# Feed-forward phase: new order of the row pairs, earlier stores of finished hidden blocks, in-place last weight sum, and the hand-over to the second matrix product

A Trainium2 kernel in Tile, reviewed for correctness before it was run.

## The reference

~~~python
import jax, jax.numpy as jnp
from jax import lax
import numpy as np
D_MODEL = 1024
BATCH = 1
SEQ = 1024
DEPTH = 1
N_MIXERS = 2
EPS = 1e-6
N_MEM = 256
MEM_HEADS = 4
MEM_HEAD_DIM = 64
MEM_WIDTH = MEM_HEADS * MEM_HEAD_DIM
MIX_WIDTH = D_MODEL - MEM_WIDTH
ML_HEADS = 4
ML_V_DIM = MIX_WIDTH // ML_HEADS
ML_QK_DIM = ML_V_DIM // 2
ML_CONV = 4
ML_CHUNK = 128
ML_IN_WIDTH = 2 * ML_HEADS * ML_QK_DIM + 2 * MIX_WIDTH + 2 * ML_HEADS + MEM_WIDTH
MLA_HEADS = 12
MLA_NOPE = 64
MLA_ROPE = 32
MLA_V = MIX_WIDTH // MLA_HEADS
MLA_Q_RANK = 384
MLA_KV_RANK = 256
MLA_IN_WIDTH = MLA_Q_RANK + MLA_KV_RANK + MLA_ROPE + MEM_WIDTH
ROPE_THETA = 10000.0
Q_BLOCK = 128
D_FF = 4 * D_MODEL
kernel_name = 'hybrid_mlstm_mla_memory_trunk'
F32 = jnp.float32
def rms_norm(x, g):
    xf = x.astype(F32)
    y = xf * lax.rsqrt(jnp.mean(xf * xf, axis=-1, keepdims=True) + EPS)
    return (y * g.astype(F32)).astype(x.dtype)
def squared_relu_mlp(h, w1, w2):
    return jnp.square(jax.nn.relu(h @ w1)) @ w2
def memory_cross_attention(q_mem, mem_k, mem_v):
    B, S, _ = q_mem.shape
    q = q_mem.reshape(B, S, MEM_HEADS, MEM_HEAD_DIM)
    s = jnp.einsum('bqhd,bmhd->bhqm', q, mem_k).astype(F32) * (MEM_HEAD_DIM ** -0.5)
    p = jax.nn.softmax(s, axis=-1).astype(mem_v.dtype)
    o = jnp.einsum('bhqm,bmhd->bqhd', p, mem_v)
    return o.reshape(B, S, MEM_WIDTH)
def causal_short_conv(x, w):
    K = w.shape[0]
    S = x.shape[1]
    xp = jnp.pad(x, ((0, 0), (K - 1, 0), (0, 0)))
    return sum(xp[:, j:j + S] * w[j] for j in range(K))
def mlstm_chunkwise(q, k, v, log_i, log_f):
    B, S, H, dk = q.shape
    dv = v.shape[-1]
    L = ML_CHUNK
    nc = S // L
    def chunks(t):
        t = t.astype(F32).reshape((B, nc, L) + t.shape[2:])
        return jnp.moveaxis(t, 1, 0).swapaxes(2, 3)
    causal = jnp.tril(jnp.ones((L, L), dtype=bool))
    def step(carry, inp):
        C, n, m = carry
        qc, kc, vc, ic, fc = inp
        b = jnp.cumsum(fc, axis=-1)
        log_w = jnp.where(causal, b[..., :, None] - b[..., None, :] + ic[..., None, :], -jnp.inf)
        log_inter = b + m[..., None]
        m_t = jnp.maximum(log_inter, jnp.max(log_w, axis=-1))
        w = jnp.exp(log_w - m_t[..., None])
        a_inter = jnp.exp(log_inter - m_t)
        s = jnp.einsum('bhjd,bhsd->bhjs', qc, kc) * w
        num = jnp.einsum('bhjs,bhsv->bhjv', s, vc) + a_inter[..., None] * jnp.einsum('bhjd,bhdv->bhjv', qc, C)
        den = jnp.sum(s, axis=-1) + a_inter * jnp.einsum('bhjd,bhd->bhj', qc, n)
        h = num / jnp.maximum(jnp.abs(den), jnp.exp(-m_t))[..., None]
        b_end = b[..., -1]
        log_u = b_end[..., None] - b + ic
        m_new = jnp.maximum(b_end + m, jnp.max(log_u, axis=-1))
        u = jnp.exp(log_u - m_new[..., None])
        decay = jnp.exp(b_end + m - m_new)
        uk = kc * u[..., None]
        C = decay[..., None, None] * C + jnp.einsum('bhsd,bhsv->bhdv', uk, vc)
        n = decay[..., None] * n + jnp.sum(uk, axis=2)
        return (C, n, m_new), h
    init = (jnp.zeros((B, H, dk, dv), F32), jnp.zeros((B, H, dk), F32), jnp.zeros((B, H), F32))
    _, hs = lax.scan(step, init, (chunks(q), chunks(k), chunks(v), chunks(log_i), chunks(log_f)))
    return jnp.moveaxis(hs.swapaxes(2, 3), 0, 1).reshape(B, S, H, dv)
def mlstm_mixer(h, mem_k, mem_v, w_in, b_igate, b_fgate, w_conv, w_hnorm, w_out):
    B, S, _ = h.shape
    qk_w = 2 * ML_HEADS * ML_QK_DIM
    cuts = [qk_w, qk_w + MIX_WIDTH, qk_w + 2 * MIX_WIDTH,
            qk_w + 2 * MIX_WIDTH + ML_HEADS, qk_w + 2 * MIX_WIDTH + 2 * ML_HEADS]
    qk, v, o_pre, i_pre, f_pre, q_mem = jnp.split(h @ w_in, cuts, axis=-1)
    qk = jax.nn.silu(causal_short_conv(qk, w_conv))
    q, k = jnp.split(qk, 2, axis=-1)
    q = q.reshape(B, S, ML_HEADS, ML_QK_DIM)
    k = k.reshape(B, S, ML_HEADS, ML_QK_DIM) * (ML_QK_DIM ** -0.5)
    v = v.reshape(B, S, ML_HEADS, ML_V_DIM)
    log_i = (i_pre + b_igate).astype(F32)
    log_f = jax.nn.log_sigmoid((f_pre + b_fgate).astype(F32))
    h_cell = mlstm_chunkwise(q, k, v, log_i, log_f).astype(h.dtype)
    h_cell = rms_norm(h_cell, w_hnorm)
    y_ml = h_cell.reshape(B, S, MIX_WIDTH) * jax.nn.sigmoid(o_pre)
    y_mem = memory_cross_attention(q_mem, mem_k, mem_v)
    return jnp.concatenate([y_ml, y_mem], axis=-1) @ w_out
def rope_cos_sin(positions):
    inv = ROPE_THETA ** (-jnp.arange(0, MLA_ROPE, 2, dtype=F32) / MLA_ROPE)
    ang = positions.astype(F32)[..., None] * inv
    return jnp.cos(ang), jnp.sin(ang)
def apply_rope(x, cos, sin):
    xf = x.astype(F32)
    x1, x2 = jnp.split(xf, 2, axis=-1)
    return jnp.concatenate([x1 * cos - x2 * sin, x2 * cos + x1 * sin], axis=-1).astype(x.dtype)
def mla_causal_attention(q_nope, q_rope, k_nope, k_rope, v):
    B, S, H, _ = q_nope.shape
    nb = S // Q_BLOCK
    scale = (MLA_NOPE + MLA_ROPE) ** -0.5
    k_pos = jnp.arange(S)
    def block(i):
        start = i * Q_BLOCK
        qn = lax.dynamic_slice_in_dim(q_nope, start, Q_BLOCK, axis=1)
        qr = lax.dynamic_slice_in_dim(q_rope, start, Q_BLOCK, axis=1)
        s = (jnp.einsum('bqhd,bkhd->bhqk', qn, k_nope)
             + jnp.einsum('bqhd,bkd->bhqk', qr, k_rope)).astype(F32) * scale
        q_pos = start + jnp.arange(Q_BLOCK)
        s = jnp.where(k_pos[None, :] <= q_pos[:, None], s, -jnp.inf)
        p = jax.nn.softmax(s, axis=-1).astype(v.dtype)
        return jnp.einsum('bhqk,bkhd->bqhd', p, v)
    out = lax.map(block, jnp.arange(nb))
    return jnp.moveaxis(out, 0, 1).reshape(B, S, H * MLA_V)
def mla_mixer(h, cos, sin, mem_k, mem_v, w_in, w_qnorm, w_uq, w_kvnorm, w_ukv, w_out):
    B, S, _ = h.shape
    cuts = [MLA_Q_RANK, MLA_Q_RANK + MLA_KV_RANK, MLA_Q_RANK + MLA_KV_RANK + MLA_ROPE]
    c_q, c_kv, k_rope, q_mem = jnp.split(h @ w_in, cuts, axis=-1)
    q = (rms_norm(c_q, w_qnorm) @ w_uq).reshape(B, S, MLA_HEADS, MLA_NOPE + MLA_ROPE)
    q_nope, q_rope = q[..., :MLA_NOPE], q[..., MLA_NOPE:]
    kv = (rms_norm(c_kv, w_kvnorm) @ w_ukv).reshape(B, S, MLA_HEADS, MLA_NOPE + MLA_V)
    k_nope, v = kv[..., :MLA_NOPE], kv[..., MLA_NOPE:]
    q_rope = apply_rope(q_rope, cos[:, :, None, :], sin[:, :, None, :])
    k_rope = apply_rope(k_rope, cos, sin)
    y_mla = mla_causal_attention(q_nope, q_rope, k_nope, k_rope, v)
    y_mem = memory_cross_attention(q_mem, mem_k, mem_v)
    return jnp.concatenate([y_mla, y_mem], axis=-1) @ w_out
def setup_inputs(seed: int = 0) -> dict:
    key = jax.random.key(seed)
    ks = jax.random.split(key, 32)
    def dense(k, fi, fo):
        return jax.random.normal(k, (fi, fo), F32) * (fi ** -0.5)
    def gain(k, *shape):
        return 1.0 + 0.02 * jax.random.normal(k, shape, F32)
    x = jax.random.normal(ks[0], (BATCH, SEQ, D_MODEL), F32)
    mem = jax.random.normal(ks[1], (BATCH, N_MEM, D_MODEL), F32)
    positions = (jax.random.randint(ks[2], (BATCH, 1), 0, 1024, dtype=jnp.int32)
                 + jnp.arange(SEQ, dtype=jnp.int32)[None, :])
    return {
        'x': x,
        'mem': mem,
        'positions': positions,
        'mem_norm': gain(ks[3], D_MODEL),
        'w_mem_kv': dense(ks[4], D_MODEL, 2 * MEM_WIDTH),
        'norm_mix0': gain(ks[5], D_MODEL),
        'w_in0': dense(ks[6], D_MODEL, ML_IN_WIDTH),
        'b_igate0': 0.1 * jax.random.normal(ks[7], (ML_HEADS,), F32),
        'b_fgate0': jnp.linspace(3.0, 6.0, ML_HEADS, dtype=F32) + 0.1 * jax.random.normal(ks[8], (ML_HEADS,), F32),
        'w_conv0': jax.random.normal(ks[9], (ML_CONV, 2 * ML_HEADS * ML_QK_DIM), F32) * (ML_CONV ** -0.5),
        'w_hnorm0': gain(ks[10], ML_HEADS, ML_V_DIM),
        'w_out0': dense(ks[11], D_MODEL, D_MODEL),
        'norm_ffn0': gain(ks[12], D_MODEL),
        'w_ff1_0': dense(ks[13], D_MODEL, D_FF),
        'w_ff2_0': dense(ks[14], D_FF, D_MODEL),
        'norm_mix1': gain(ks[15], D_MODEL),
        'w_in1': dense(ks[16], D_MODEL, MLA_IN_WIDTH),
        'w_qnorm1': gain(ks[17], MLA_Q_RANK),
        'w_uq1': dense(ks[18], MLA_Q_RANK, MLA_HEADS * (MLA_NOPE + MLA_ROPE)),
        'w_kvnorm1': gain(ks[19], MLA_KV_RANK),
        'w_ukv1': dense(ks[20], MLA_KV_RANK, MLA_HEADS * (MLA_NOPE + MLA_V)),
        'w_out1': dense(ks[21], D_MODEL, D_MODEL),
        'norm_ffn1': gain(ks[22], D_MODEL),
        'w_ff1_1': dense(ks[23], D_MODEL, D_FF),
        'w_ff2_1': dense(ks[24], D_FF, D_MODEL),
        'final_norm': gain(ks[25], D_MODEL),
    }
def reference(x, mem, positions, mem_norm, w_mem_kv,
              norm_mix0, w_in0, b_igate0, b_fgate0, w_conv0, w_hnorm0, w_out0,
              norm_ffn0, w_ff1_0, w_ff2_0,
              norm_mix1, w_in1, w_qnorm1, w_uq1, w_kvnorm1, w_ukv1, w_out1,
              norm_ffn1, w_ff1_1, w_ff2_1, final_norm):
    Bm = mem.shape[0]
    mem_k, mem_v = jnp.split(rms_norm(mem, mem_norm) @ w_mem_kv, 2, axis=-1)
    mem_k = mem_k.reshape(Bm, N_MEM, MEM_HEADS, MEM_HEAD_DIM)
    mem_v = mem_v.reshape(Bm, N_MEM, MEM_HEADS, MEM_HEAD_DIM)
    cos, sin = rope_cos_sin(positions)
    ffn_params = [(norm_ffn0, w_ff1_0, w_ff2_0), (norm_ffn1, w_ff1_1, w_ff2_1)]
    for layer in range(DEPTH):
        if layer % N_MIXERS == 0:
            x = x + mlstm_mixer(rms_norm(x, norm_mix0), mem_k, mem_v,
                                w_in0, b_igate0, b_fgate0, w_conv0, w_hnorm0, w_out0)
        else:
            x = x + mla_mixer(rms_norm(x, norm_mix1), cos, sin, mem_k, mem_v,
                              w_in1, w_qnorm1, w_uq1, w_kvnorm1, w_ukv1, w_out1)
        g, w1, w2 = ffn_params[layer]
        x = x + squared_relu_mlp(rms_norm(x, g), w1, w2)
    return rms_norm(x, final_norm)
_drawn_inputs = setup_inputs
def setup_inputs(seed=0):
    import zlib
    import numpy as np
    out = dict(_drawn_inputs(seed))
    spreads = {}
    factors = {'mem_norm': 8.0,
     'norm_mix0': 3.179,
     'b_igate0': 64.0,
     'w_hnorm0': 64.284,
     'norm_ffn0': 11.645,
     'final_norm': 22.371}
    for name, (base, spread) in spreads.items():
        noise = np.random.default_rng([zlib.crc32(name.encode()), seed]).standard_normal(out[name].shape)
        drawn = base * np.exp(spread * noise) if base else spread * noise
        out[name] = __import__('jax').numpy.asarray(drawn.astype(out[name].dtype))
    for name, factor in factors.items():
        out[name] = (out[name] * factor).astype(out[name].dtype)
    return out
~~~

## The kernel before

This version passed the check below.

Parts that the change does not touch are left out, as marked.

~~~python
from contextlib import ExitStack
import concourse.bass as bass
import concourse.tile as tile
from concourse import mybir
from concourse.masks import make_identity
from concourse._compat import with_exitstack
F32 = mybir.dt.float32
F32R = mybir.dt.float32r
AF = mybir.ActivationFunctionType
ALU = mybir.AluOpType
AX = mybir.AxisListType
P = 128
D = 1024
KB = D // P
S = 1024
HT = 512
TPH = HT // P
NMEM = 256
H = 4
DK = 96
DV = 192
VA = DV + 2
VCOL = 2 * DV + 4
DFF = 4096
NPAIR = DFF // (2 * P)
NCH = NPAIR // 2
EPS = 1e-6
SQK = 0.25 * DK ** -0.5
SMEM = 64 ** -0.5
@with_exitstack
def trunk_kernel(ctx, tc, a, out):
    nc = tc.nc
    V, A, G, T = nc.vector, nc.scalar, nc.gpsimd, nc.tensor
    const = ctx.enter_context(tc.tile_pool(name="const", bufs=1))
    wpool = ctx.enter_context(tc.tile_pool(name="w", bufs=1))
    qkx = ctx.enter_context(tc.tile_pool(name="qkx", bufs=2))
    cm = ctx.enter_context(tc.tile_pool(name="cm", bufs=2))
    psum = ctx.enter_context(tc.tile_pool(name="ps", bufs=8, space=bass.MemoryType.PSUM))
    dram = ctx.enter_context(tc.tile_pool(name="dr", bufs=2, space=bass.MemoryType.DRAM))
    def ps(name):
        return psum.tile([P, 512], F32, tag="ps", name=name)
    small = const.tile([P, 4 * KB + 32], F32, name="small")
    nc.scalar.dma_start(small[:, :4 * KB + 24], a["cols"])
    ones = const.tile([P, P], F32, name="ones")
    V.memset(ones, 1.0)
    spare = const.tile([P, 1], F32, name="spare")
# ... lines 47 to 50 left out
    ident = const.tile([P, P], F32, name="ident")
    make_identity(nc, ident)
    tri = const.tile([P, P], F32, name="tri")
    G.affine_select(tri, ones, pattern=[[1, P]], compare_op=ALU.is_ge, fill=0.0,
                    base=0, channel_multiplier=-1)
    last = cm.tile([P, P], F32, name="last", bufs=1)
    G.affine_select(last, ones, pattern=[[0, P]], compare_op=ALU.is_ge, fill=0.0,
                    base=-(P - 1), channel_multiplier=1)
    ones_r = cm.tile([P, P], F32R, name="ones_r", bufs=1)
    V.tensor_copy(ones_r, ones)
    mhalf = const.tile([P, 16], F32, name="mhalf")
# ... lines 62 to 64 left out
    gbias = const.tile([P, 2 * H], F32, name="gbias")
    xa = const.tile([P, 2, KB, HT], F32R, name="xa")
# ... lines 67 to 74 left out
    def load_w(src, n, name, pool=None, engine=G):
        raw = wpool.tile([P, 512], F32, tag="raw", name=f"r_{name}", bufs=4)
        nc.sync.dma_start(raw[:, :n], src)
        if pool:
            w = pool.tile([P, 2, 2, 512], F32R, tag="hb", name=f"w_{name}", bufs=10)
            w = w[:, :, 0]
        else:
            w = wpool.tile([P, 2, 512], F32R, tag="w", name=f"w_{name}", bufs=5)
# ... lines 83 to 86 left out
        return w
    def mm3(out, lh, ll, rh, rl, start, stop, goes_on=False, keep=lambda i: None):
        keep(T.matmul(out, lhsT=lh, rhs=rh, start=start, stop=False, skip_group_check=goes_on))
        keep(T.matmul(out, lhsT=lh, rhs=rl, start=False, stop=False, skip_group_check=goes_on))
# ... lines 91 to 97 left out
    def add_square(acc, src, first, nm):
# ... lines 99 to 101 left out
        else:
            sq = cm.tile([P, HT], F32, tag="tmp", name=f"sq_{nm}")
            A.activation(sq[:, :n], src, AF.Square)
            V.tensor_tensor(acc[:, :n], acc[:, :n], sq[:, :n], ALU.add)
    def rms(acc, n, nm, parts=None):
# ... lines 107 to 114 left out
        t = cm.tile([P, HT], F32, tag="tmp", name=f"rt_{nm}")
        V.transpose(t[:, :n], p[:, :n])
        c = cm.tile([P, 2, 16], F32, tag="rms_c", name=f"rc_{nm}")
# ... lines 118 to 120 left out
        r = cm.tile([P, HT], F32, tag="rms_r", name=f"rr_{nm}")
        V.transpose(r[:, :n], c[:, 1, :nb].unsqueeze(2).broadcast_to([P, nb, 32]))
        return r, c[:, 1, :]
    def fast_rms(sums, n, nm):
# ... lines 125 to 128 left out
        t = cm.tile([P, HT], F32, tag="tmp", name=f"rt_{nm}")
        V.transpose(t[:, :n], p[:, :n])
        c = cm.tile([P, 88], F32, tag="rms_o", name=f"rc_{nm}")[:, :48].rearrange("p (i b) -> p i b", i=3)
# ... lines 132 to 138 left out
        r = cm.tile([P, HT], F32, tag="rms_r", name=f"rr_{nm}")
        V.transpose(r[:, :n], y.unsqueeze(2).broadcast_to([P, nb, 32]))
        return r
    def rms_cols(c, n, nm):
        nt = n // P
        r = cm.tile([P, TPH], F32, tag="rms_k", name=f"rk_{nm}")
# ... lines 145 to 148 left out
    x1d = dram.tile([2, P, KB, HT], F32, tag="x1d", name="x1d", bufs=1)
    hd = dram.tile([NPAIR, P, 7, HT], F32, tag="hd", name="hd", bufs=1)
    later = []
    def wait(n):
        for _ in range(n):
            yield
    def run(dense, side=(), every=1, finish=True):
        side = iter(side)
        for i, _ in enumerate(dense):
# ... lines 158 to 168 left out
    mem = att.enter_context(tc.tile_pool(name="mem", bufs=1))
    at = att.enter_context(tc.tile_pool(name="at", bufs=1))
    kbd = mem.tile([P, 2, 2, 2 * NMEM], F32R, name="kbd")
    vmem = mem.tile([P, 2, 2, 2, 3, 64], F32R, name="vmem")
    halo = at.tile([P, 6, 3], F32, name="halo")
    whn = at.tile([P, H * DV], F32, name="whn")
    st = {}
    def load_x(h, k):
        raw = wpool.tile([P, HT], F32, tag="xr", name=f"x{h}{k}", bufs=2)
# ... lines 178 to 185 left out
    def conv(h, b, qk):
        d = b + b // 3
        raw = qk[:, d]
        acc = at.tile([P, HT], F32, tag="cacc", name=f"ca{h}{b}", bufs=2)
# ... lines 190 to 198 left out
        th = cm.tile([P, HT], F32, tag="tmp", name=f"ct{h}{b}")
# ... lines 200 to 203 left out
    def project_qk(h):
        qk = qkx.tile([P, 8, HT], F32, tag="qk", name=f"qk{h}")
        st["qk", h] = qk
        acc = cm.tile([P, HT], F32, tag="acc", name=f"acc{h}")
# ... lines 208 to 232 left out
    def project_v(h):
        gi = at.tile([P, H, TPH], F32, tag="gi", name=f"gi{h}")
        gf = at.tile([P, H, TPH], F32, tag="gf", name=f"gf{h}")
        vs = []
        for t in range(TPH):
            v = at.tile([P, H, VA], F32, tag="v", name=f"v{h}{t}", bufs=4)
# ... lines 239 to 259 left out
    def project_o(h, nxt=None):
        gs = [at.tile([P, H, DV], F32, tag="g", name=f"g{h}{t}", bufs=4) for t in range(TPH)]
        st["g", h] = gs
        after = []
        hr = at.tile([P, TPH], F32, tag="hr", name=f"hr{h}", bufs=2)
# ... lines 265 to 287 left out
    def project_qmem(h):
        qm = mem.tile([P, 2, 2, HT], F32R, tag="qm", name=f"qm{h}")
        st["qm", h] = qm
        for b in range(2):
# ... lines 292 to 300 left out
            t = at.tile([P, HT], F32, tag="cacc", name=f"qmt{h}{b}", bufs=2)
# ... lines 302 to 304 left out
    def memory_load():
        xm = qkx.tile([P, KB, 2, NMEM], F32R, tag="qk", name="xm")
        acc = cm.tile([P, HT], F32, tag="acc", name="accm")
        for k in range(KB):
            raw = wpool.tile([P, HT], F32, tag="xr", name=f"xm{k}", bufs=2)
# ... lines 310 to 314 left out
    def memory_kv():
        xm, acc = st["xm"]
        zero = at.tile([P, HT], F32, tag="cacc", name="zero", bufs=2)
# ... lines 318 to 332 left out
        for b, p in enumerate(pk):
            t = at.tile([P, HT], F32, tag="cacc", name=f"mkt{b}", bufs=2)
# ... lines 335 to 357 left out
        for t in range(2):
            s = at.tile([P, HT], F32, tag="cacc", name=f"mvt{t}", bufs=2)
# ... lines 360 to 364 left out
    def gates(h):
        n = H * TPH
        fl = lambda t: t.rearrange("p h c -> p (h c)")
        nt = lambda nm, bufs=1: at.tile([P, n], F32, tag=nm, name=f"{nm}{h}", bufs=bufs)
        f, ii = fl(st["gf", h]), fl(st["gi", h])
        e, u, l, a_c = nt("ge"), nt("gu"), nt("gl"), nt("ga", 2)
        bp, end = (at.tile([P, 2 * n], F32, tag=nm, name=f"{nm}{h}") for nm in ("gbp", "gend"))
# ... lines 372 to 375 left out
        A.activation(l, u, AF.Ln)
        V.scalar_tensor_tensor(u, u, -1.0, e, ALU.add, ALU.subtract)
        V.tensor_tensor(l, l, u, ALU.subtract)
        V.scalar_tensor_tensor(l, f, 0.0, l, ALU.min, ALU.subtract)
        yield from wait(3)
        p = ps(f"gb{h}")
        T.matmul(p[:, 0:n], lhsT=tri, rhs=l, start=True, stop=True)
        V.tensor_copy(b_s, p[:, 0:n])
        V.tensor_tensor(a_c, ii, b_s, ALU.subtract)
        yield from wait(2)
        pt = ps(f"ga{h}")
        T.transpose(pt[:n, :P], in_=a_c, identity=ident)
        aT = cm.tile([P, HT], F32, tag="tmp", name=f"gaT{h}")[:n, :2 * P].rearrange("p (i j) -> p i j", i=2)
        V.tensor_copy(aT[:, 0], pt[:n, :P])
        V.tensor_tensor_scan(aT[:, 1], aT[:, 0], aT[:, 0], -3.0e38, ALU.max, ALU.max)
        pd = dram.tile([n, P], F32, tag="pd", name=f"pd{h}")
        nc.sync.dma_start(pd, aT[:, 1])
        yield
        pn = ps(f"gp{h}")
        T.transpose(pn[:, :n], in_=aT[:, 1], identity=ident[:n, :n])
        V.tensor_copy(pnat, pn[:, :n])
        yield
        T.matmul(pn[:, n:3 * n], lhsT=last, rhs=bp, start=True, stop=True)
        V.tensor_copy(end, pn[:, n:3 * n])
        mp = at.tile([P, H, TPH + 1], F32, tag="mprev", name=f"mp{h}", bufs=2)
# ... lines 401 to 404 left out
        for i in range(H):
            V.tensor_tensor_scan(mp[:, i, 1:], pmax[:, i * TPH:(i + 1) * TPH], bend[:, i * TPH:(i + 1) * TPH],
                                 mp[:, i, 0:1], ALU.max, ALU.add)
        st["mp"] = mp
        v3 = lambda t: t.rearrange("p (h c) -> p h c", c=TPH)
        m0 = mp[:, :, :TPH]
        uu, dec, emn, mend = nt("guu", 2), nt("gdec", 2), nt("gemn", 2), nt("gme")
        V.tensor_tensor(v3(mend), m0, v3(pmax), ALU.max)
        V.tensor_tensor(uu, a_c, mend, ALU.subtract)
        A.activation(uu, uu, AF.Exp)
        V.tensor_tensor(v3(dec), m0, v3(mend), ALU.subtract)
        A.activation(dec, dec, AF.Exp)
        V.tensor_tensor(v3(emn), m0, v3(pnat), ALU.max)
        V.tensor_tensor(emn, emn, b_s, ALU.add)
        A.activation(emn, emn, AF.Exp, scale=-1.0)
        st["gt", h] = dict(a=v3(a_c), mp=mp, u=v3(uu), dec=v3(dec), emn=v3(emn), pd=pd)
        yield
    def mlstm_chunk(h, t):
        c = h * TPH + t
        tok = slice(t * P, (t + 1) * P)
        nm = f"{c}"
        qk, v, gt = st["qk", h], st["v", h][t], st["gt", h]
        m = at.tile([P, H, P], F32, tag="m", name=f"m{nm}", bufs=2)
        src = gt["pd"].rearrange("(h c) j -> c h j", c=TPH)[t]
        nc.sync.dma_start(m, src.unsqueeze(0).broadcast_to([P, H, P]))
        V.tensor_tensor(m, m, gt["mp"][:, :, t].unsqueeze(2).broadcast_to([P, H, P]), ALU.max)
        w = at.tile([P, H, P], F32, tag="wt", name=f"wt{nm}", bufs=2)
# ... lines 432 to 435 left out
        if c > 0:
            qa = m
            for i in range(H):
                A.activation(qa[:DK, i], m[:DK, i], AF.Exp, bias=gt["mp"][:DK, i, t:t + 1], scale=-1.0)
            V.scalar_tensor_tensor(qa[:DK], qk[:DK, 0:4, tok], SQK, qa[:DK], ALU.mult, ALU.mult)
        p_s = ps(f"s{nm}")
        for i in range(H):
            T.matmul(p_s[:, i * P:(i + 1) * P], lhsT=qk[:DK, 4 + i, tok], rhs=qk[:DK, i, tok], start=True, stop=True)
        V.scalar_tensor_tensor(w.rearrange("p h j -> p (h j)"), p_s, SQK, w.rearrange("p h j -> p (h j)"),
                               ALU.mult, ALU.mult)
        if c < 2 * TPH - 1:
            pk = ps(f"k{nm}")
            for i in range(H):
                T.transpose(pk[:, i * DK:(i + 1) * DK], in_=qk[:DK, 4 + i, tok], identity=ident[:DK, :DK])
            uk = at.tile([P, H, DK], F32, tag="uk", name=f"uk{nm}", bufs=2)
            V.tensor_tensor(uk, pk[:, :H * DK].rearrange("p (h d) -> p h d", d=DK),
                            gt["u"][:, :, t].unsqueeze(2).broadcast_to([P, H, DK]), ALU.mult)
        yield
        C = st.get("C")
        pn = [ps(f"n{nm}{j}") for j in range(2)]
        for i in range(H):
            o = pn[i // 2][:, (i % 2) * VA:(i % 2) * VA + DV + 1]
            T.matmul(o, lhsT=w[:, i], rhs=v[:, i, :DV + 1], start=True, stop=c == 0)
            if c > 0:
                T.matmul(o, lhsT=qa[:DK, i], rhs=C[:, i, :DV + 1], start=False, stop=True)
        if c < 2 * TPH - 1:
            pc = [ps(f"c{nm}{j}") for j in range(2)]
            C2 = at.tile([DK, H, VA], F32, tag="C", name=f"C{nm}", bufs=2)
            for i in range(H):
                o = pc[i // 2][:DK, (i % 2) * VA:(i % 2) * VA + DV + 1]
                T.matmul(o, lhsT=uk[:, i], rhs=v[:, i, :DV + 1], start=True, stop=True)
                if c == 0:
                    V.tensor_copy(C2[:, i, :DV + 1], o)
                else:
                    V.scalar_tensor_tensor(C2[:, i, :DV + 1], C[:, i, :DV + 1], gt["dec"][:DK, i, t:t + 1], o,
                                           ALU.mult, ALU.add)
            st["C"] = C2
        yield
        y, g = at.tile([P, H * DV], F32, tag="y", name=f"y{nm}", bufs=4), st["g", h][t]
        st["y", h, t] = y
        sc = at.tile([P, 5, H], F32, tag="sc", name=f"sc{nm}", bufs=2)
# ... lines 477 to 486 left out
        V.scalar_tensor_tensor(t1, ss, 1.0 / DV, t1, ALU.mult, ALU.mult)
        V.tensor_scalar(t1, t1, EPS, None, ALU.add)
        G.tensor_tensor(rs, t1, mhalf[:, :H], ALU.pow)
        V.scalar_tensor_tensor(col, rec, 0.5, rs, ALU.mult, ALU.mult)
# ... lines 491 to 493 left out
    def scores(h, t):
        c, tok, qm = h * TPH + t, slice(t * P, (t + 1) * P), st["qm", h]
        cst = at.tile([P, 3, H], F32, tag="cst", name=f"cst{c}", bufs=2)
        nmax, sm, rs = (cst[:, i] for i in range(3))
        prs = []
        for b in range(2):
            own = slice(2 * b, 2 * b + 2)
            p = ps(f"cs{c}{b}")
            mm3(p, qm[:, b, 0, tok], qm[:, b, 1, tok], kbd[:, b, 0], kbd[:, b, 1], True, True)
            pv = p.rearrange("p (e m) -> p e m", e=2)
            V.tensor_reduce(nmax[:, own], pv, AX.X, ALU.max)
            V.tensor_scalar(nmax[:, own], nmax[:, own], -SMEM, None, ALU.mult)
            pr = at.tile([P, 2, NMEM], F32, tag="pr", name=f"pr{c}{b}", bufs=2)
            for e in range(2):
# ... lines 508 to 511 left out
            for e in range(2):
                V.tensor_scalar(pr[:, e], pr[:, e], rs[:, 2 * b + e:2 * b + e + 1], None, ALU.mult)
            prs.append(pr)
        return prs
# ... lines 516 to 536 left out
    def tiles(h):
        st["ym", h] = at.tile([P, 2, HT], F32, tag="ym", name=f"ym{h}", bufs=2)
        pT = qkx.tile([P, 2 * H, 2, 2 * P], F32R, tag="qk", name=f"pT{h}")
# ... lines 540 to 557 left out
    def project_out(h, nxt=None):
        acc = cm.tile([P, HT], F32, tag="acc", name=f"facc{h}")
        st["facc", h] = acc
        for b in range(KB):
            res = wpool.tile([P, HT], F32, tag="xr", name=f"res{h}{b}", bufs=2)
            nc.sync.dma_start(res, a["xT"][h, :, b])
            p = ps(f"wo{h}{b}")
            for u in range(2):
                w = load_w(a["w_out"][b, u], 512, f"wo{h}{b}{u}")
                for kk in range(4):
                    k = 4 * u + kk
                    c = slice(kk * P, (kk + 1) * P)
                    mm3(p, w[:, 0, c], w[:, 1, c], xa[:, 0, k], xa[:, 1, k], k == 0, k == KB - 1)
                if b == KB - 1 and nxt:
                    for k in range(4 * u, 4 * u + 4):
                        nxt(k)
                if u == 0:
                    yield
            if b == 0:
                x1 = st["x1", h] = qkx.tile([P, KB, HT], F32, tag="qk", name=f"x1{h}")
            V.tensor_tensor(x1[:, b], p, res, ALU.add)
            if h and b == KB - 1:
                sq = st["last_sq"] = cm.tile([P, HT], F32, tag="tmp", name="sq_last")
                st["squared"] = A.activation(sq, x1[:, b], AF.Square).ins
            else:
                add_square(acc, x1[:, b], b == 0, f"f{h}{b}")
            if b % 2:
                nc.sync.dma_start(x1d[h, :, b - 1:b + 1], x1[:, b - 1:b + 1])
            yield
    chunks = lambda h: seq(*(mlstm_chunk(h, t) for t in range(TPH)))
    run(project_qk(0))
    nc.sync.dma_start(gbias, a["gbias"].partition_broadcast(P))
    nc.sync.dma_start(whn, a["whn"].partition_broadcast(P))
    run(project_v(0), memory_load())
    run(seq(memory_kv(), project_qmem(0)), seq(wait(4), gates(0)))
# ... lines 593 to 597 left out
    att.close()
    fp = ctx.enter_context(tc.tile_pool(name="ff", bufs=1))
    def right_tile(nm):
        return fp.tile([P, 2, 2, HT], F32R, tag="hb", name=nm, bufs=10)
    B11, B21, B22, T1, T2 = ([right_tile(f"{nm}_{k}") for k in range(2)] for nm in ("B11", "B21", "B22", "T1", "T2"))
    T3, T4 = ([xa[:, :, k:k + 2] for k in (b, b + 2)] for b in (0, 4))
    gain = lambda b: g_ffn[:, b:b + 1]
    ORDER = ("1", "2", "6", "5", "7", "4", "3")
    BEGUN = 6
    def w_parts(pool, srcs, nm, homes=None, on=None, both=None, on_v="36"):
        raw = {}
        def load(key):
            tag, bufs = ("xr", 2) if key == "22" else ("raw", 4)
            r = wpool.tile([P, 512], F32, tag=tag, name=f"r_{nm}{key}", bufs=bufs)
            nc.sync.dma_start(r, srcs[key])
            raw[key] = r
        if both is not None:
            r = pool.tile([P, 2, 512], F32, tag="hraw", name=f"r_{nm}", bufs=2)
            nc.sync.dma_start(r, both.rearrange("i p c -> p i c"))
            raw["11"], raw["21"] = r[:, 0], r[:, 1]
        for key in srcs:
            if key in raw:
                continue
            if not homes:
                load(key)
            elif key in homes:
                raw[key] = homes[key]
                nc.sync.dma_start(raw[key], srcs[key])
        sums, made = {}, {}
        def comb(key, x, y, op):
            t = pool.tile([P, 512], F32, tag="sum", name=f"{key}_{nm}", bufs=3)
            i = (on or G).tensor_tensor(t, x, y, op)
            if on:
                tc.keep_in_program_order(i)
            sums[key] = t
            return t
        def add_up():
            comb("S1", raw["21"], raw["22"], ALU.add)
            comb("S2", sums["S1"], raw["11"], ALU.subtract)
        if homes:
            add_up()
            comb("S3", raw["11"], raw["21"], ALU.subtract)
        def get(i):
            if i not in made:
                made[i] = make(i, on or lows)
            return made[i]
        lows = None
        def again(*keys):
            nonlocal lows
            lows = V
            for key in keys:
                load(key)
        get.again = again
        def make(i, lows):
            if i == "1":
                src = raw["11"]
            elif i == "2":
                src = raw["12"]
            elif i == "6":
                if "S2" not in sums:
                    add_up()
                src = sums["S2"]
            elif i == "5":
                src = sums["S1"]
            elif i == "7":
                src = sums.get("S3") or comb("S3", raw["11"], raw["21"], ALU.subtract)
            elif i == "4":
                src = raw["22"]
            else:
                src = comb("S4", raw["12"], sums["S2"], ALU.subtract)
            w = wpool.tile([P, 2, 512], F32R, tag="w", name=f"w{i}_{nm}", bufs=5)
            first_part_of(w[:, 0], src)
            engine = lows or (V if i in on_v else G)
            low = engine.tensor_tensor(w[:, 1], src, w[:, 0], ALU.subtract)
            if lows:
                tc.keep_in_program_order(low)
            return w
        return get
    def pair_parts(p, homes=None, on=None):
        return w_parts(fp, {f"{i + 1}{j + 1}": a["w_ff1"][2 * p + i, j] for i in range(2) for j in range(2)},
                       f"a{p}", homes, on, a["w_ff1"][2 * p:2 * p + 2, 0] if p > 1 else None,
                       "3645" if p < BEGUN else "36")
    x0, dense = st["x1", 0], project_out(1)
    hraw = [fp.tile([P, 2, HT], F32, tag="hraw", name=f"hs_{i}", bufs=2) for i in range(2)]
    for i, _ in enumerate(dense):
        if i == 4:
            r = rms(st["facc", 0], HT, "f0", [T2[0][:, i, 0] for i in range(2)])[0]
            tc.keep_in_program_order(A.preload_act_table_set("natural_log_exp_and_others"))
        if i >= 6 and i < 14:
            b = i - 6
            V.scalar_tensor_tensor(x0[:, b], x0[:, b], gain(b), r, ALU.mult, ALU.mult)
            t = (B11 if b < 4 else B21)[b % 4 // 2][:, :, b % 2]
            split(t[:, 0], t[:, 1], x0[:, b])
        if i == 8:
            a0 = pair_parts(0, {"21": hraw[1][:, 0], "22": hraw[1][:, 1], "11": hraw[0][:, 1]})
            a0.again()
    x1_ = st["x1", 1]
    def other_half():
        r = fast_rms([(ones, st["facc", 1]), (ones, st["last_sq"])], HT, "f1")
        keep = tc.keep_in_program_order
        def high(dst, b, src):
            A.activation(dst[b // 2][:, 0, b % 2], src, AF.Copy)
        def low(dst, b, src):
            keep(V.tensor_tensor(dst[b // 2][:, 1, b % 2], src, dst[b // 2][:, 0, b % 2], ALU.subtract))
        def norm(k):
            keep(V.scalar_tensor_tensor(x1_[:, k], x1_[:, k], gain(k), r, ALU.mult, ALU.mult))
        def t1(b):
            keep(V.tensor_tensor(x0[:, b], x1_[:, b], x0[:, b], ALU.subtract))
            high(T1, b, x0[:, b])
        norm(0)
# ... lines 708 to 712 left out
        for b in range(4):
# ... lines 714 to 717 left out
            yield
            keep(V.tensor_tensor(x0[:, b], x1_[:, b + 4], x0[:, b], ALU.subtract))
            high(T2, b, x0[:, b])
            yield
# ... lines 722 to 728 left out
        for b in range(4):
            keep(V.tensor_tensor(x1_[:, b], x1_[:, b + 4], x1_[:, b], ALU.subtract))
            high(T3, b, x1_[:, b])
            yield
# ... lines 733 to 737 left out
        for b in range(4):
            keep(V.tensor_tensor(x0[:, b + 4], x0[:, b + 4], x0[:, b], ALU.subtract))
            high(T4, b, x0[:, b + 4])
            high(B22, b, x1_[:, b + 4])
            yield
            if b:
                low(T4, b - 1, x0[:, b + 3])
                yield
        low(T4, 3, x0[:, 7])
        yield
        for b in range(4):
            low(B22, b, x1_[:, b + 4])
            yield
    right = {"1": B11, "2": B21, "6": T2, "5": T1, "7": T3, "4": T4, "3": B22}
    SLOT = {i: n for n, i in enumerate(ORDER)}
    def product1(bank, w, i, start):
        r = right[i]
        for k in range(4):
            c = slice(k * P, (k + 1) * P)
            mm3(bank, w[:, 0, c], w[:, 1, c], r[k // 2][:, 0, k % 2], r[k // 2][:, 1, k % 2],
                start and k == 0, k == 3, not start, tc.keep_in_program_order)
    def relu_square(dst, src):
        A.activation(dst, src, AF.Relu)
        A.activation(dst, dst, AF.Square)
    class Pair:
        pass
    def early():
        pairs = [Pair() for _ in range(BEGUN)]
        units, steps = {}, None
        def unit(u):
            if u < 2 * BEGUN:
                units[u] = load_w(a["w_ff1"][u // 2 * 2, u % 2], 512, f"e{u}", engine=G if u < 5 else V)
            elif u - 2 * BEGUN < 3:
                a0("657"[u - 2 * BEGUN])
        def sum_up(o):
            tc.keep_in_program_order(V.tensor_tensor(o.s0, o.s0, o.Y, ALU.add))
        for u in range(3):
            unit(u)
# ... lines 776 to 778 left out
        for j in range(2 * BEGUN):
            o = pairs[j // 2]
            if j % 2 == 0:
                o.p, o.X = j // 2, ps(f"fX{j // 2}")
                product1(o.X, units.pop(j), "1", True)
                if o.p:
                    tag = ("acc", "acc", "tmp", "tmp", "rms_r")[o.p - 1]
                    o.s0 = cm.tile([P, HT], F32, tag=tag, name=f"hs{o.p}")
                else:
                    o.s0 = hraw[0][:, 0]
                A.activation(o.s0, o.X, AF.Copy)
            else:
                o.Y = ps(f"fY{o.p}")
                if j == 1:
                    steps = other_half()
                    next(steps)
                    with tc.issue_after(st["sum_end"]):
                        product1(o.Y, units.pop(j), "2", True)
                else:
                    product1(o.Y, units.pop(j), "2", True)
            n = 4
            if j:
                unit(j + 4)
                n -= 1
            if j >= 2 and j % 2 == 0:
                sum_up(pairs[j // 2 - 1])
                n -= 1
            if j >= 2:
                for _ in range(n):
                    next(steps, None)
        return pairs, steps, sum_up
    def first_part(p):
        o = begun.get(p) or Pair()
        o.w = pair_parts(p, on=V if p == 1 else None) if p else a0
        if p not in begun:
            o.p, o.X, o.Y, o.Z = p, ps(f"fX{p}"), None, None
            product1(o.X, o.w("1"), "1", True)
        if p > 1:
            o.h = qkx.tile([P, 7, HT], F32, tag="qk", name=f"hq{p}")
            o.s = [o.h[:, SLOT[i]] for i in "173"]
        elif p:
            o.s = [None, hraw[1][:, 1], cm.tile([P, HT], F32, tag="rms_r", name="hs_1")]
        else:
            o.s = [None, hraw[0][:, 1], hraw[1][:, 0]]
        if p in begun:
            o.s[0] = o.s0
        else:
            A.activation(o.s[0], o.X, AF.Copy)
        return o
    def second_part(o):
        if o.p not in begun:
            o.Y = ps(f"fY{o.p}")
            product1(o.Y, o.w("2"), "2", True)
            V.tensor_tensor(o.s[0], o.s[0], o.Y, ALU.add)
            relu_square(o.s[0], o.s[0])
    def third_part(o):
        product1(o.X, o.w("6"), "6", False)
        A.activation(o.s[1], o.X, AF.Copy)
    def product5(o):
        o.Z = ps(f"fZ{o.p}")
        product1(o.Z, o.w("5"), "5", True)
    def product7(o):
        product1(o.X, o.w("7"), "7", False)
        A.activation(o.s[2], o.X, AF.Copy)
    def sixth_part(o):
        if o.p < 2:
            o.h = qkx.tile([P, 7, HT], F32, tag="qk", name=f"hq{o.p}")
        else:
            product7(o)
        h22 = o.h[:, SLOT["3"]]
        V.tensor_tensor(h22, o.s[2], o.Z, ALU.add)
        if o.p in begun:
            relu_square(o.h[:, SLOT["1"]], o.s[0])
        relu_square(h22, h22)
    def fourth_part(o):
        product1(o.X, o.w("4"), "4", False)
        h21 = o.h[:, SLOT["2"]]
        relu_square(h21, o.X)
    def fifth_part(o):
        product1(o.Z, o.w("3"), "3", False)
        h12 = o.h[:, SLOT["7"]]
        V.tensor_tensor(h12, o.s[1], o.Z, ALU.add)
        relu_square(h12, h12)
        if o.p < NPAIR - 2:
            h11, h21, t2, t1, _, t4, h22 = (o.h[:, n] for n in range(7))
            V.tensor_tensor(t1, h12, h11, ALU.subtract)
            V.tensor_tensor(h12, h22, h12, ALU.subtract)
            V.tensor_tensor(t2, h22, t1, ALU.subtract)
            V.tensor_tensor(t4, h21, t2, ALU.subtract)
            nc.sync.dma_start(hd[o.p], o.h)
        else:
            for n in (0, 1, 4, 6):
                nc.sync.dma_start(hd[o.p, :, n], o.h[:, n])
    begun, steps, sum_up = early()
    begun, old = {o.p: o for o in begun}, None
    def go_on(n):
        for _ in range(n):
            next(steps, None)
    for p in range(NPAIR):
        cur = first_part(p)
        if p == 0:
            cur.w.again("12", "22")
            third_part(cur)
            sum_up(begun[BEGUN - 1])
            go_on(4)
            product5(cur)
            go_on(2)
            product7(cur)
        elif p == 1:
            third_part(cur)
            go_on(1)
            product5(cur)
            go_on(3)
            product7(cur)
            go_on(4)
            sixth_part(old)
            fourth_part(old)
            go_on(4)
            sixth_part(cur)
            fifth_part(old)
        elif p in begun:
            third_part(cur)
            fourth_part(old)
            product5(cur)
            fifth_part(old)
            sixth_part(cur)
        else:
            fourth_part(old)
            second_part(cur)
            fifth_part(old)
            third_part(cur)
            product5(cur)
            sixth_part(cur)
        old = cur
    x1 = []
    def load_x1(h):
        x1.append(qkx.tile([P, KB, HT], F32, tag="qk", name=f"xo{h}"))
        for b in range(0, KB, 4):
            nc.sync.dma_start(x1[h][:, b:b + 2], x1d[h, :, b:b + 2])
        for b in range(2, KB, 4):
            nc.sync.dma_start(x1[h][:, b:b + 2], x1d[h, :, b:b + 2])
    def right_parts(c, n):
        raw = fp.tile([P, 2, HT], F32, tag="hraw", name=f"hr{c}{n}", bufs=2)
        nc.sync.dma_start(raw, hd[2 * c:2 * c + 2, :, n].rearrange("q p t -> p q t"))
        t = right_tile(f"hb{c}{n}")
        split(t[:, 0], t[:, 1], raw)
        return t
    def product2(banks, w, r, start):
        for e in range(2):
            for k in range(2):
                c = slice((2 * e + k) * P, (2 * e + k + 1) * P)
                mm3(banks[e], w[:, 0, c], w[:, 1, c], r[:, 0, k], r[:, 1, k], start and k == 0, k == 1, not start)
    def add_out(i, h, o, banks):
        for e in range(2):
            x = x1[h][:, 4 * i + o.ob + e]
            V.tensor_tensor(x, x, banks[e], ALU.add)
    def two(nm, o):
        return [ps(f"{nm}{o.c}{o.ob}{e}") for e in range(2)]
    def quarter_first(c, q, rights):
        o = Pair()
        o.c, o.ob, o.r = c, 2 * q, rights
        o.w = w_parts(fp, {f"{i + 1}{j + 1}": a["w_ff2"][c, q, i, j] for i in range(2) for j in range(2)}, f"b{c}{q}")
        o.X = two("gX", o)
        if "1" not in rights:
            rights["1"] = right_parts(c, SLOT["1"])
        product2(o.X, o.w("1"), rights["1"], True)
        add_out(0, 0, o, o.X)
        return o
    def step(o, i):
        if i not in o.r:
            o.r[i] = right_parts(o.c, SLOT[i])
        if i == "2":
            o.Y = two("gY", o)
            product2(o.Y, o.w(i), o.r[i], True)
            add_out(0, 0, o, o.Y)
        elif i == "6":
            product2(o.X, o.w(i), o.r[i], False)
            add_out(0, 1, o, o.X)
        elif i == "5":
            o.Z = two("gZ", o)
            product2(o.Z, o.w(i), o.r[i], True)
            add_out(1, 1, o, o.Z)
        elif i == "7":
            product2(o.X, o.w(i), o.r[i], False)
            add_out(1, 1, o, o.X)
        elif i == "4":
            product2(o.X, o.w(i), o.r[i], False)
            add_out(1, 0, o, o.X)
        else:
            product2(o.Z, o.w(i), o.r[i], False)
            add_out(0, 1, o, o.Z)
    last_pair, old = old, None
    queue.clear()
    for c in range(NCH - 1):
        rights = {}
        for q in range(2):
            if c == 0 and q == 0:
                rights["1"] = right_parts(c, SLOT["1"])
                load_x1(0)
            cur = quarter_first(c, q, rights)
            if c == 0 and q == 0:
                fourth_part(last_pair)
                rights["2"] = right_parts(c, SLOT["2"])
                fifth_part(last_pair)
                load_x1(1)
            if old:
                step(old, "4")
            step(cur, "2")
            if old:
                step(old, "3")
            for i in ("6", "5", "7"):
                step(cur, i)
            old = cur
    step(old, "4")
    step(old, "3")
    def last_chunk():
        c = NCH - 1
        hs = {(j, h): right_parts(c, n) for (j, h), n in
              {(0, 0): 0, (1, 0): 1, (0, 1): 4, (1, 1): 6}.items()}
        ws, waiting, outs, late = {}, None, [], []
        for h, t0, n in ((0, 0, HT), (1, 0, HT // 2), (1, HT // 2, HT // 2)):
            tok = slice(t0, t0 + n)
            acc = cm.tile([P, HT], F32, tag="acc", name=f"oacc{h}{t0}")
            for b in range(KB):
                i, q, e = b // 4, b // 2 % 2, b % 2
                if t0 == 0 and e == 0:
                    for j in range(2):
                        ws[b, j] = load_w(a["w_ff2"][c, q, i, j], 512, f"f2{b}{j}{h}",
                                          fp if h and b > 3 else None)
                p = ps(f"f2{b}{h}{t0}")
                for j in range(2):
                    w = ws[b - e, j]
                    for k in range(2):
                        cc = slice((2 * e + k) * P, (2 * e + k + 1) * P)
                        mm3(p[:, :n], w[:, 0, cc], w[:, 1, cc], hs[j, h][:, 0, k, tok], hs[j, h][:, 1, k, tok],
                            j == 0 and k == 0, j == 1 and k == 1)
                x = x1[h][:, b, tok]
                V.tensor_tensor(x, x, p[:, :n], ALU.add)
                if b < KB - 2 or t0 == 0:
                    add_square(acc, x, b == 0, f"o{h}{t0}{b}")
                else:
                    sq = fp.tile([P, HT], F32, tag="sum", name=f"sq_o{h}{t0}{b}", bufs=3)
                    A.activation(sq[:, :n], x, AF.Square)
                    late.append(sq)
                if waiting and b == 3:
                    outs.append(finish(*waiting))
            while outs:
                outs.pop()()
            if not late:
                late = fp.tile([P, 2, 2, HT], F32R, tag="hb", name=f"sum_o{h}{t0}", bufs=10)[:, 0]
# ... lines 1029 to 1033 left out
        finish(*waiting)()
    def finish(h, t0, n, sums):
        tok = slice(t0, t0 + n)
        r = fast_rms(sums, n, f"o{h}{t0}")
        on_pool = {(0, 0): range(KB), (1, 0): (0, 1, 3, 4, 5, 7), (1, HT // 2): (3, 7)}[h, t0]
        def write():
            for b in range(KB):
# ... lines 1041 to 1043 left out
                if b % 2:
                    nc.sync.dma_start(out[h, :, b - 1:b + 1, tok], x1[h][:, b - 1:b + 1, tok])
        return write
    last_chunk()
def _lay_out(i):
# ... lines 1049 to 1072 left out
    return {
# ... lines 1074 to 1085 left out
        "w_out": blocks(i["w_out0"]),
        "w_ff1": blocks(i["w_ff1_0"]),
        "w_ff2": c(i["w_ff2_0"].reshape(NCH, 2, 2, P, 2, 2, 2, P).transpose(0, 5, 4, 2, 3, 6, 1, 7)
                   .reshape(NCH, 2, 2, 2, P, 512)),
    }
def kernel(**inputs):
# ... lines 1092 to 1098 left out
    aps = {k: nc.dram_tensor(k, v.shape, mybir.dt.from_np(v.dtype), kind="ExternalInput").ap()
           for k, v in arrays.items()}
    out = nc.dram_tensor("out", (2, P, KB, HT), F32, kind="ExternalOutput").ap()
    with tile.TileContext(nc, schedule_with_timeline_sim=True) as tc:
        trunk_kernel(tc, aps, out)
    r = run_bass_kernel_spmd(nc, [arrays], core_ids=[0])
# ... lines 1105 to 1107 left out
~~~

## The change

The six pairs whose first products were computed early are now interleaved with pairs that start from nothing, through `ROW`, so that tensor-heavy and evacuation-heavy pairs alternate. Pair 6 comes third and borrows a free half of `hraw[0]` until a `qk` slot opens. Finished hidden blocks go to DRAM in parts as the pair proceeds instead of all at the end of the pair. `S4` overwrites `S2` to relieve the `sum` tag, and the first add and product "2" of the first quarter of the second product are queued behind the last work of the first.

~~~diff
--- before.py
+++ after.py
@@ -603,8 +603,9 @@
     T3, T4 = ([xa[:, :, k:k + 2] for k in (b, b + 2)] for b in (0, 4))
     gain = lambda b: g_ffn[:, b:b + 1]
     ORDER = ("1", "2", "6", "5", "7", "4", "3")
     BEGUN = 6
+    ROW = [0, 1, 6, 2, 7, 3, 8, 4, 9, 5, *range(10, NPAIR)]
     def w_parts(pool, srcs, nm, homes=None, on=None, both=None, on_v="36"):
         raw = {}
         def load(key):
             tag, bufs = ("xr", 2) if key == "22" else ("raw", 4)
@@ -623,10 +624,10 @@
             elif key in homes:
                 raw[key] = homes[key]
                 nc.sync.dma_start(raw[key], srcs[key])
         sums, made = {}, {}
-        def comb(key, x, y, op):
-            t = pool.tile([P, 512], F32, tag="sum", name=f"{key}_{nm}", bufs=3)
+        def comb(key, x, y, op, t=None):
+            t = pool.tile([P, 512], F32, tag="sum", name=f"{key}_{nm}", bufs=3) if t is None else t
             i = (on or G).tensor_tensor(t, x, y, op)
             if on:
                 tc.keep_in_program_order(i)
             sums[key] = t
@@ -663,9 +664,9 @@
                 src = sums.get("S3") or comb("S3", raw["11"], raw["21"], ALU.subtract)
             elif i == "4":
                 src = raw["22"]
             else:
-                src = comb("S4", raw["12"], sums["S2"], ALU.subtract)
+                src = comb("S4", raw["12"], sums["S2"], ALU.subtract, sums["S2"])
             w = wpool.tile([P, 2, 512], F32R, tag="w", name=f"w{i}_{nm}", bufs=5)
             first_part_of(w[:, 0], src)
             engine = lows or (V if i in on_v else G)
             low = engine.tensor_tensor(w[:, 1], src, w[:, 0], ALU.subtract)
@@ -674,9 +675,9 @@
             return w
         return get
     def pair_parts(p, homes=None, on=None):
         return w_parts(fp, {f"{i + 1}{j + 1}": a["w_ff1"][2 * p + i, j] for i in range(2) for j in range(2)},
-                       f"a{p}", homes, on, a["w_ff1"][2 * p:2 * p + 2, 0] if p > 1 else None,
+                       f"a{p}", homes, on, a["w_ff1"][2 * p:2 * p + 2, 0] if p not in ROW[:3] else None,
                        "3645" if p < BEGUN else "36")
     x0, dense = st["x1", 0], project_out(1)
     hraw = [fp.tile([P, 2, HT], F32, tag="hraw", name=f"hs_{i}", bufs=2) for i in range(2)]
     for i, _ in enumerate(dense):
@@ -749,14 +750,17 @@
             low(B22, b, x1_[:, b + 4])
             yield
     right = {"1": B11, "2": B21, "6": T2, "5": T1, "7": T3, "4": T4, "3": B22}
     SLOT = {i: n for n, i in enumerate(ORDER)}
+    def keep_order(i):
+        tc.keep_in_program_order(i)
+        st["last_product"] = i.ins
     def product1(bank, w, i, start):
         r = right[i]
         for k in range(4):
             c = slice(k * P, (k + 1) * P)
             mm3(bank, w[:, 0, c], w[:, 1, c], r[k // 2][:, 0, k % 2], r[k // 2][:, 1, k % 2],
-                start and k == 0, k == 3, not start, tc.keep_in_program_order)
+                start and k == 0, k == 3, not start, keep_order)
     def relu_square(dst, src):
         A.activation(dst, src, AF.Relu)
         A.activation(dst, dst, AF.Square)
     class Pair:
@@ -812,28 +816,36 @@
         o.w = pair_parts(p, on=V if p == 1 else None) if p else a0
         if p not in begun:
             o.p, o.X, o.Y, o.Z = p, ps(f"fX{p}"), None, None
             product1(o.X, o.w("1"), "1", True)
-        if p > 1:
-            o.h = qkx.tile([P, 7, HT], F32, tag="qk", name=f"hq{p}")
-            o.s = [o.h[:, SLOT[i]] for i in "173"]
-        elif p:
+        if p == 0:
+            o.s = [None, hraw[0][:, 1], hraw[1][:, 0]]
+        elif p == 1:
             o.s = [None, hraw[1][:, 1], cm.tile([P, HT], F32, tag="rms_r", name="hs_1")]
-        else:
-            o.s = [None, hraw[0][:, 1], hraw[1][:, 0]]
+        elif p == ROW[2]:
+            o.s = [hraw[0][:, 0], None, None]
+        else:
+            home(o)
         if p in begun:
             o.s[0] = o.s0
         else:
             A.activation(o.s[0], o.X, AF.Copy)
         return o
+    def home(o):
+        o.h = qkx.tile([P, 7, HT], F32, tag="qk", name=f"hq{o.p}")
+        o.s = [o.h[:, SLOT[i]] for i in "173"]
     def second_part(o):
-        if o.p not in begun:
-            o.Y = ps(f"fY{o.p}")
-            product1(o.Y, o.w("2"), "2", True)
-            V.tensor_tensor(o.s[0], o.s[0], o.Y, ALU.add)
+        o.Y = ps(f"fY{o.p}")
+        product1(o.Y, o.w("2"), "2", True)
+        V.tensor_tensor(o.s[0], o.s[0], o.Y, ALU.add)
+        if o.p != ROW[2]:
             relu_square(o.s[0], o.s[0])
     def third_part(o):
         product1(o.X, o.w("6"), "6", False)
+        if o.p == ROW[2]:
+            s0 = o.s[0]
+            home(o)
+            relu_square(o.s[0], s0)
         A.activation(o.s[1], o.X, AF.Copy)
     def product5(o):
         o.Z = ps(f"fZ{o.p}")
         product1(o.Z, o.w("5"), "5", True)
@@ -849,33 +861,35 @@
         V.tensor_tensor(h22, o.s[2], o.Z, ALU.add)
         if o.p in begun:
             relu_square(o.h[:, SLOT["1"]], o.s[0])
         relu_square(h22, h22)
+        for n in (0, 6):
+            nc.sync.dma_start(hd[o.p, :, n], o.h[:, n])
     def fourth_part(o):
         product1(o.X, o.w("4"), "4", False)
         h21 = o.h[:, SLOT["2"]]
         relu_square(h21, o.X)
+        nc.sync.dma_start(hd[o.p, :, 1], o.h[:, 1])
     def fifth_part(o):
         product1(o.Z, o.w("3"), "3", False)
         h12 = o.h[:, SLOT["7"]]
-        V.tensor_tensor(h12, o.s[1], o.Z, ALU.add)
+        st["h12"] = V.tensor_tensor(h12, o.s[1], o.Z, ALU.add).ins
         relu_square(h12, h12)
         if o.p < NPAIR - 2:
             h11, h21, t2, t1, _, t4, h22 = (o.h[:, n] for n in range(7))
             V.tensor_tensor(t1, h12, h11, ALU.subtract)
             V.tensor_tensor(h12, h22, h12, ALU.subtract)
             V.tensor_tensor(t2, h22, t1, ALU.subtract)
             V.tensor_tensor(t4, h21, t2, ALU.subtract)
-            nc.sync.dma_start(hd[o.p], o.h)
-        else:
-            for n in (0, 1, 4, 6):
-                nc.sync.dma_start(hd[o.p, :, n], o.h[:, n])
+            nc.sync.dma_start(hd[o.p, :, 2:6], o.h[:, 2:6])
+        else:
+            nc.sync.dma_start(hd[o.p, :, 4], o.h[:, 4])
     begun, steps, sum_up = early()
     begun, old = {o.p: o for o in begun}, None
     def go_on(n):
         for _ in range(n):
             next(steps, None)
-    for p in range(NPAIR):
+    for p in ROW:
         cur = first_part(p)
         if p == 0:
             cur.w.again("12", "22")
             third_part(cur)
@@ -892,18 +906,20 @@
             product7(cur)
             go_on(4)
             sixth_part(old)
             fourth_part(old)
-            go_on(4)
-            sixth_part(cur)
-            fifth_part(old)
+            first = old
         elif p in begun:
             third_part(cur)
             fourth_part(old)
+            fifth_part(old)
             product5(cur)
-            fifth_part(old)
             sixth_part(cur)
         else:
+            if p == ROW[2]:
+                go_on(4)
+                sixth_part(old)
+                fifth_part(first)
             fourth_part(old)
             second_part(cur)
             fifth_part(old)
             third_part(cur)
@@ -941,9 +957,8 @@
         o.X = two("gX", o)
         if "1" not in rights:
             rights["1"] = right_parts(c, SLOT["1"])
         product2(o.X, o.w("1"), rights["1"], True)
-        add_out(0, 0, o, o.X)
         return o
     def step(o, i):
         if i not in o.r:
             o.r[i] = right_parts(o.c, SLOT[i])
@@ -977,14 +992,21 @@
                 load_x1(0)
             cur = quarter_first(c, q, rights)
             if c == 0 and q == 0:
                 fourth_part(last_pair)
-                rights["2"] = right_parts(c, SLOT["2"])
                 fifth_part(last_pair)
                 load_x1(1)
+                rights["2"] = right_parts(c, SLOT["2"])
+                with tc.issue_after(st["h12"]):
+                    add_out(0, 0, cur, cur.X)
+                with tc.issue_after(st["last_product"]):
+                    step(cur, "2")
+            else:
+                add_out(0, 0, cur, cur.X)
             if old:
                 step(old, "4")
-            step(cur, "2")
+            if c or q:
+                step(cur, "2")
             if old:
                 step(old, "3")
             for i in ("6", "5", "7"):
                 step(cur, i)
~~~

## The check

The check is the build for the chip, then a run in the instruction-level simulator with its race detector on. The run must end, and the outputs must be finite and agree with the reference within bounds. The ways it can end:

A. it passes
B. a data race: two accesses to the same memory (SBUF, PSUM or DRAM) that nothing orders, a PSUM bank conflict among them
C. a semaphore race: a wait that different increments can meet, or an increment or clear that is not ordered with a wait and can change what the wait sees
D. deadlock or hang: instructions wait on each other for ever, whether the build finds the cycle, the simulator stops, or the run times out
E. NaN or inf turns up in an output or on the way
F. wrong values: finite, but they differ from the reference by more than the check allows
G. a read of memory that was never written or still holds another tile's data, or an access out of bounds
H. the build refuses the kernel: no space, an operand or instruction that the hardware rules do not allow, or a check of the builder such as low-precision accumulation
I. the chip stops the program with an error

## The review, before the run

**PSUM banks (8).** After `early()`, X0–X5 are live, and Z0 and Z1 make eight. X6 is the next bank. It is first written in `first_part(6)`, after `fourth_part(0)` has drained X0 through `relu_square(h21, o.X)`. Y6 comes after `fifth_part(first)` frees Z0 and `fourth_part(1)` frees X1. Z6 comes after `fifth_part(1)` frees Z1. At p=2, X6 and Z6 are both drained before `product5(cur)`. Later iterations hold at most seven. At the hand-over X15, Z15 and two gX banks are live, and gY follows. No cycle.

**`qk` slots (2).** The first-write order is x0, x1_, hq0, hq1, hq6, hq2, hq7 and so on.
- hq1 needs x1_ released. The last `go_on(4)` moved, but it still precedes `sixth_part(old)` for pair 1.
- hq6 is first written in `third_part(6)`, after `fifth_part(first)` issued hq0's last store.
- hq2 is first written in `third_part(2)`, after `fifth_part(1)`.
- hq7 is written already in `first_part(7)`, and `fifth_part(6)` ran at p=2.

**`hraw`.** Pair 6 copies X6 into `hraw[0][:, 0]`, pair 0's old `s0`. Its last reader there is `relu_square(o.h[:, SLOT["1"]], o.s[0])` in `sixth_part(0)`, earlier in the program and on the same tile, so the dependency is tracked. Pair 0's `s[1]` is the other half and stays intact. `p not in ROW[:3]` stops pair 6 from taking an `hraw` tile. Pair 2 takes the first one, after `third_part(6)` and `fifth_part(1)` have finished with both.

**`raw` (4) and `xr` (2).** This is the tightest count. When pair 6 loads, a0 holds "12" and a1 holds "11", "12" and "21". S3 of pair 1 frees two of these, so a6 "11" and "12" get slots. a6 "21" waits for `S4` of pair 0 in `fifth_part(first)`. That step needs only a0's own data, and `w("6")`, which reads a6 "21", comes later still. a6 "22" takes the `xr` slot freed by w4 of pair 0. No wait closes on itself.

**`sum` (3).** S2 of the old pair plus S1 and S2 of the current pair make three. With `fifth_part(old)` now before `product5(cur)`, a separate S4 tile would have been a fourth. Writing into `sums["S2"]` avoids that. The only other reader of S2 is `w("6")`, made and cached earlier, and the write after those reads is ordered. An in-place elementwise subtract with matching indices is safe.

**`w` (5).** Each `w` is created in the order in which the tensor engine consumes it, and `keep_order` keeps that order.

**Products.** `fifth_part(0)` needs B22 complete, and its lows still come from the last `go_on(4)` before it. Each pair keeps X as 1, 6, 7, 4 and Z as 5, 3, with every copy between its two accumulations. `fourth_part(1)` follows `sixth_part(1)`, so `o.h` exists.

**Early stores.** Slots 0 and 6 are final at the end of `sixth_part`: slot 0 comes from `second_part`, `third_part(6)` or `sixth_part`. Slot 1 is final in `fourth_part`. `fifth_part` writes only slots 2–5 and then stores `2:6`. Together these are all seven slots for pairs 0–13. Pairs 14 and 15 store 0, 6, 1 and 4, which are exactly what `last_chunk` reads.

**Hand-over.** `quarter_first` no longer adds X. Both branches call `add_out(0, 0, cur, cur.X)` once, and `step(cur, "2")` runs once through `if c or q`. X is read before product "6" continues in it. `issue_after(st["h12"])` and `issue_after(st["last_product"])` point back to earlier Vector and Tensor instructions, so the edges by themselves, slots and banks aside, add no cycle.

**Names and shapes.** `home` and `first` are bound before use. `hd[o.p, :, 2:6]` matches `o.h[:, 2:6]`. No new SBUF is allocated.

**Numerics.** The arithmetic and the order of the adds are unchanged.

The place that deserves the least trust is the p = 6 iteration, where `raw`, `sum`, `qk`, `hraw` and PSUM are all near full at once. Counted slot by slot, each wait points to earlier work or to work that does not depend on the waiter.

Chances: A 0.87, B 0.02, C 0.01, D 0.05, E 0.01, F 0.02, G 0.01, H 0.01, I 0.00.

Forecast: A.

## The result

The version passed the check.

## An earlier try

An earlier version of this change deadlocked:

~~~text
DeadlockException: Deadlock detected!
Tile r_a812_5331 (needed by I-5332, InstDMACopy from kernel.py::613) is waiting for a slot of tag 'raw' of pool 'w' (bufs=4); all of that tag's slots are held by r_a212_4964, r_a312_5220, r_a612_4780, r_a712_5075.
Tile r_a3_5218 (needed by I-5219, InstDMACopy from kernel.py::617) is waiting for a slot of tag 'hraw' of pool 'ff' (bufs=2); all of that tag's slots are held by r_a2_4962, r_a7_5073.
Tile S4_a6_5007 (needed by I-5008, InstTensorTensor from kernel.py::630) is waiting for a slot of tag 'sum' of pool 'ff' (bufs=3); all of that tag's slots are held by S1_a2_4969, S2_a2_4971, S2_a6_4902.
Tile r_a322_5222 (needed by I-5223, InstDMACopy from kernel.py::613) is waiting for a slot of tag 'xr' of pool 'w' (bufs=2); all of that tag's slots are held by r_a222_4966, r_a722_5077.
If the tiles on a line above must be live at the same time, raise bufs= for their tag or give some of them another tag.
  line 1124, in kernel: with tile.TileContext(nc, schedule_with_timeline_sim=True) as tc:
~~~

From that version to this one:

~~~diff
--- before.py
+++ after.py
@@ -619,20 +619,20 @@
         for key in srcs:
             if key in raw:
                 continue
             if not homes:
                 load(key)
             elif key in homes:
                 raw[key] = homes[key]
                 nc.sync.dma_start(raw[key], srcs[key])
         sums, made = {}, {}
-        def comb(key, x, y, op):
-            t = pool.tile([P, 512], F32, tag="sum", name=f"{key}_{nm}", bufs=3)
+        def comb(key, x, y, op, t=None):
+            t = pool.tile([P, 512], F32, tag="sum", name=f"{key}_{nm}", bufs=3) if t is None else t
             i = (on or G).tensor_tensor(t, x, y, op)
             if on:
                 tc.keep_in_program_order(i)
             sums[key] = t
             return t
         def add_up():
             comb("S1", raw["21"], raw["22"], ALU.add)
             comb("S2", sums["S1"], raw["11"], ALU.subtract)
         if homes:
@@ -659,19 +659,19 @@
                     add_up()
                 src = sums["S2"]
             elif i == "5":
                 src = sums["S1"]
             elif i == "7":
                 src = sums.get("S3") or comb("S3", raw["11"], raw["21"], ALU.subtract)
             elif i == "4":
                 src = raw["22"]
             else:
-                src = comb("S4", raw["12"], sums["S2"], ALU.subtract)
+                src = comb("S4", raw["12"], sums["S2"], ALU.subtract, sums["S2"])
             w = wpool.tile([P, 2, 512], F32R, tag="w", name=f"w{i}_{nm}", bufs=5)
             first_part_of(w[:, 0], src)
             engine = lows or (V if i in on_v else G)
             low = engine.tensor_tensor(w[:, 1], src, w[:, 0], ALU.subtract)
             if lows:
                 tc.keep_in_program_order(low)
             return w
         return get
     def pair_parts(p, homes=None, on=None):
~~~

## Why

The one difference between the earlier try and this version is where S4 is written, so that run decides the riskiest place.

**`sum` tag, three slots.** `ROW` begins 0, 1, 6, 2, so the fourth trip has `cur` = 2 and `old` = 6. Its branch runs `third_part(cur)`, `fourth_part(old)`, `fifth_part(old)`, `product5(cur)`.

In code order the tiles are S2_a6, made in trip three, then S1_a2 and S2_a2, made by `add_up()` in `third_part(2)`, then S4_a6, asked for in `fifth_part(6)`. In the earlier try S4_a6 was the waiter and those three tiles held every slot.
- S2_a6 is last read by S4_a6 itself.
- S2_a2 is last read by S4 of pair 2, which in the earlier try is itself a `sum` tile first written after S4_a6.
- S1_a2 is last read when w5 of pair 2 is made, in `product5(2)`, after `fifth_part(6)`. Tiles of tag `w` are first written in code order, so w5 of pair 2 stands behind w3 of pair 6, and w3 needs S4_a6.

That closes the cycle. The other waits fit as consequences: r_a612 is read by S4_a6, r_a222 by w4 of pair 2, which comes after w3 of pair 6, and r_a2 by S3 of pair 2.

This version passes `sums["S2"]` as the output tile:

`src = comb("S4", raw["12"], sums["S2"], ALU.subtract, sums["S2"])`

S4 then asks for no slot. The values survive because w6 is the only other reader of S2. `third_part`, or `early()` for pair 0, makes w6 before `fifth_part` of the same pair, and `made` caches it. For pair 0, whose sums are made at the start, asking for "3" before "6" would have split S4 in place of S2 and given wrong values if `raw["12"]` were already loaded; as it stands, `again` loads it only after `early()` has made w6, so the Python lookup would fail; for any other pair `sums["S2"]` would not yet exist and the Python lookup would fail.

**`hraw` and `raw` around pair 6.** `p not in ROW[:3]` keeps pair 6 off the `hraw` tag. With the old `p > 1`, its load would have asked for a slot while `hraw[0][:, 1]` still held pair 0's `s[1]`, read only in `fifth_part(first)`, and `hraw[1][:, 1]` held pair 1's `s[1]`, read only in `fifth_part(old)` of the same trip. The kept products place pair 6's first product ahead of both parts, so the build could not have gone on. The earlier try's list shows `hraw` held by r_a2 and r_a7 and `raw` by tiles of pairs 2, 3, 6 and 7. By then the older tiles of both tags had therefore been released.

**PSUM, eight banks.** X6 comes after `fourth_part(0)` has read X0. At that point X1 to X6, Z0 and Z1 make eight. `fifth_part(first)` frees Z0 before Y6 is wanted.

**B22.** `go_on(4)` moved to the next trip but still precedes `fifth_part(first)`, with the same number of steps before it as in the old code. Had it been placed after that call, product "3" might have read low halves that the code had not yet written; some lines of `other_half` are left out, so its steps cannot be counted exactly.

**Early stores.** Slots 0 and 6 are final at the end of `sixth_part`, slot 1 in `fourth_part`. `fifth_part` writes only slots 2 to 5 and then stores `2:6`; for the last two pairs it writes and stores slot 4 alone. A store of slot 4 before the last `relu_square` or subtract would have put unfinished data in `hd`.

**Hand-over.** `add_out(0, 0, cur, cur.X)` runs once on each path, before product "6" adds to the same banks. Both `issue_after` targets are earlier instructions, and the pass shows that they close no cycle. A missing `add_out` would have lost product "1" from that output quarter.

**Not settled.** Only the S4 slip was run. The other slips are read from the code and not run. Nothing shows how many slots or banks were spare in the passing build, the size of the numerical error, or any gain in time.

## On a chip

The pass shows nothing about the time on a chip, which is what the new pair order and the earlier stores are for. The X and Z chains resume with `start` false after another engine has read the bank, and the Trainium skill's page "PSUM — Partial Sum Buffer" says that the written-bits persist until a first matmul of a group clears that bank, which supports this use. No chip run of this kernel is shown.

## The review in hindsight

The forecast was right, and the deciding step is in the `sum` paragraph: "With `fifth_part(old)` now before `product5(cur)`, a separate S4 tile would have been a fourth." The three tiles counted there, S2 of the old pair and S1 and S2 of the current one, are exactly the three holders in the earlier try's message. The review also checked that w6, the other reader of S2, is made and cached first, which is what makes the in-place write safe.

Two small flaws remain. The review gave the least trust to the p = 6 iteration, listing `sum` among its tight resources. The swapped order is in the `p in begun` branch, and the earlier try stuck on S4_a6, which is asked for in the next trip, p = 2. The review also did not say why a fourth tile could never get a slot. The reason is that w5 of the current pair, the last use of S1, is first written after w3 of the old pair, which needs S4.

## What to carry to other kernels

When a change swaps two consumers in a software pipeline, recount every tag at the swap: list the live tiles and find the code line that last reads each. If the live tiles hold all of that tag's slots and each of those lines needs the newly requested tile, or must wait behind it through the first-write order of its own or another tag, the build deadlocks, as the earlier try did. Writing the result over an operand that is read for the last time removes the request without another buffer; check that every other reader of the operand comes earlier in the code, that the write is ordered after those reads, and that output and operand match element for element.
